# A change to a kernel

A Trainium2 kernel in raw Bass. Each change is traced through the code before it is run; then its result is given, and at the end why.

## The inputs

From the reference program:

~~~python
D_MODEL = 1024
BATCH = 1
SEQ = 256
DEPTH = 1
N_MIXERS = 2
N_ATTN_LAYERS = (DEPTH + N_MIXERS - 1) // N_MIXERS
N_FOURIER_LAYERS = DEPTH // N_MIXERS
N_DIFF_HEADS = 8
DIFF_HEAD_DIM = D_MODEL // N_DIFF_HEADS // 2
DIFF_V_DIM = 2 * DIFF_HEAD_DIM
Q_BLOCK = 128
N_FOURIER_GROUPS = 4
FOURIER_GROUP_DIM = D_MODEL // N_FOURIER_GROUPS
N_EXPERT_GROUPS = 4
EXPERTS_PER_GROUP = 4
N_EXPERTS = N_EXPERT_GROUPS * EXPERTS_PER_GROUP
EXPERT_TOP_K = 2
D_EXPERT = D_MODEL // 2
N_ADA = 6
ADA_INIT_SCALE = 0.5
EPS = 1e-6
N_ATTN_HEADS = 8
ATTN_HEAD_DIM = 64
KV_LATENT = 256
N_IDX_HEADS = 8
IDX_HEAD_DIM = 32
TOPK_MAX = 256
N_RWKV_HEADS = 8
RWKV_HEAD_DIM = 64
DECAY_LORA = 64
AAA_LORA = 64
GATE_LORA = 160
N_GROUPS = 4
EXPERTS_PER_GROUP_2 = 8
N_EXPERTS_2 = N_GROUPS * EXPERTS_PER_GROUP_2
D_EXPERT_2 = 512
TOP_K_EXPERTS = 2
NORM_EPS = 1e-6
GN_EPS = 64e-5
ATTN_W = N_ATTN_HEADS * ATTN_HEAD_DIM
RWKV_W = N_RWKV_HEADS * RWKV_HEAD_DIM
IDX_Q_W = N_IDX_HEADS * IDX_HEAD_DIM
def setup_inputs(seed=0):
    out = dict(first_inputs(seed))
    for name, value in second_inputs(seed + 1).items():
        if name != "x":
            out[name + "_2"] = value
    return out
def setup_inputs(seed=0):
    import zlib
    import numpy as np
    out = dict(_drawn_inputs(seed))
    spreads = {}
    factors = {'norm_mix': 6.666,
     'norm_ffn': 4.158,
     'attn_lam_q1': 3.155,
     'attn_lam_k1': 102.712,
     'attn_lam_q2': 6.639,
     'attn_lam_k2': 8.0,
     'attn_subln': 4.716,
     'router_group_b': 8.0,
     'router_expert_b': 7.964,
     'mix_norm_g_2': 4.313,
     'kv_norm_g_2': 28.621,
     'q_norm_g_2': 30.375,
     'k_norm_g_2': 32.938,
     'rwkv_w2_2': 5.41,
     'rwkv_a0_2': 7.459,
     'rwkv_k_k_2': 200.0,
     'rwkv_k_a_2': 8.0,
     'rwkv_ln_w_2': 200.0,
     'rwkv_ln_b_2': 197.439,
     'moe_norm_g_2': 14.388,
     'router_expert_bias_2': 32.474,
     'rwkv_w0_2': 2.686}
    for name, (base, spread) in spreads.items():
        noise = np.random.default_rng([zlib.crc32(name.encode()), seed]).standard_normal(out[name].shape)
        drawn = base * np.exp(spread * noise) if base else spread * noise
        out[name] = __import__('jax').numpy.asarray(drawn.astype(out[name].dtype))
    for name, factor in factors.items():
        out[name] = (out[name] * factor).astype(out[name].dtype)
    return out
~~~

## The kernel

This version passes the check below. Parts that the changes do not touch are left out, as marked.

~~~python
import math
from contextlib import ExitStack
import numpy as np
import concourse.bass as bass
from concourse import mybir
F32 = mybir.dt.float32
I32 = mybir.dt.int32
ALU = mybir.AluOpType
ACT = mybir.ActivationFunctionType
X = mybir.AxisListType.X
P = 128
S = 256
D = 1024
NT = S // P
KC = D // P
EPS = 1e-6
CELL = 4096
# ... lines 18 to 27 left out
    at, out = 0, {}
# ... lines 29 to 32 left out
def build(nc, inp, out, debug=None, until=99):
    ctx = ExitStack()
    with ctx:
# ... lines 36 to 38 left out
        def sem(name):
            if name not in sems:
                sems[name] = nc.alloc_semaphore(name)
            return sems[name]
# ... lines 43 to 62 left out
        side = sb("side", 2 * CELL)
        acc = sb("acc", 6 * D)
# ... lines 65 to 69 left out
        ident = sb("ident", P)
        ones = sb("ones", P)
        before = sb("before", P)
# ... lines 73 to 89 left out
        ps = [ctx.enter_context(nc.psum_tensor(f"ps{i}", [P, 512], F32)) for i in range(8)]
# ... lines 91 to 198 left out
        def gate_out2(act, i, bank):
            act.wait_ge(sem("g2_psum"), i + 1)
            act.activation(g_b[:, i // 2, i % 2 * 512:(i % 2 + 1) * 512], bank[:, :], ACT.Copy).then_inc(sem("g2_out"), 1)
# ... lines 202 to 238 left out
        def rms_scalar(act, n, scr, ready, apart=False):
            def square(t):
                act.wait_ge(sem(ready[0]), ready[1 + t])
                act.activation(scr[:, t * D:(t + 1) * D], x3[:, t, :], ACT.Square,
                               accum_out=small[:, 8 + t:9 + t]).then_inc(sem("ssq"), 1)
# ... lines 244 to 288 left out
        def hT_scalar(act, n):
            act.wait_ge(sem("modc_ready"), (1, 2, 3, 4)[n])
            for c in HT_SCALAR:
                act.wait_ge(sem("hT_psum"), 4 * n + c // 2 + 1)
                dst, src, scale, shift = hT_args(n, c)
                act.activation(dst, src, ACT.Identity, scale=scale, bias=shift).then_inc(sem("hT_done_a"), 1)
# ... lines 295 to 327 left out
        def router_scalar(act, k):
            act.wait_ge(sem("part_psum"), k + 1)
            act.activation(part_logits, ps[0][:, 0:S], ACT.Copy).then_inc(sem("part_out"), 1)
# ... lines 331 to 377 left out
        def start_pool(pool):
            p_step(pool.memset(ident[:, :], 0.0))
            pool.affine_select(out=ident[:, :], in_=ident[:, :], compare_op=ALU.not_equal, fill=1.0, base=0,
                               pattern=[[-1, P]], channel_multiplier=1).then_inc(sem("ident"), 1)
# ... lines 382 to 392 left out
        def start_tensor(pe):
            pe.wait_ge(sem("ident"), 1)
            pe.wait_ge(sem("c_loaded"), 32)
            pe.transpose(ps[2][:, 0:16], rowsC, ident[0:16, 0:16]).then_inc(sem("c_psum"), 1)
# ... lines 397 to 404 left out
            pe.transpose(ps[0][:, 0:P], rowsA, ident[:, :]).then_inc(sem("colsA_psum"), 1)
# ... lines 406 to 411 left out
        def start_scalar(act):
# ... lines 413 to 416 left out
            act.activation(rows_0, ps[1][:, :], ACT.Copy).then_inc(sem("rows_0"), 1)
# ... lines 418 to 424 left out
        H = 8
# ... lines 426 to 468 left out
        if True:
# ... lines 470 to 492 left out
            def attention_tensor(pe):
# ... lines 494 to 516 left out
                def scores(u):
                    h, t = u // NT, u % NT
                    if t == 0:
                        pe.wait_ge(sem("qk_out"), h + 1)
                    if u >= 2:
                        pe.wait_ge(sem("att_biased"), u - 1)
                    for w in range(2):
                        last = pe.matmul(ps[2 * (u % 2) + w][:, 0:S], qkT[w * 64:(w + 1) * 64, 0, h, t * P:(t + 1) * P],
                                         qkT[w * 64:(w + 1) * 64, 1, h, :], start=True, stop=True)
                    last.then_inc(sem("att_scores"), 1)
                def turn(u):
                    pe.wait_ge(sem("att_a"), u + 1)
                    if u:
                        pe.wait_ge(sem("att_aT"), u)
                    for k in range(2):
                        last = pe.transpose(ps[4][:, k * P:(k + 1) * P], sS[:, u % 3, k * P:(k + 1) * P], ident[:, :])
                    last.then_inc(sem("att_aT_psum"), 1)
                def av(u):
                    h = u // NT
                    pe.wait_ge(sem("att_aT"), u + 1)
                    pe.wait_ge(sem("v_out"), h + 1)
                    if u:
                        pe.wait_ge(sem("att_o"), u)
                    for k in range(2):
                        last = pe.matmul(ps[5][:, 0:P], aT[:, u % 2, k * P:(k + 1) * P],
                                         v3[:, k, h * P:(h + 1) * P], start=(k == 0), stop=(k == 1))
                    last.then_inc(sem("att_av"), 1)
                hT_wait(pe, 0)
                def rows_b():
                    pe.wait_ge(sem("rowsB_loaded"), 16 * N_ROWS_B)
                    pe.transpose(ps[5][:, 0:P], rowsB, ident[:, :]).then_inc(sem("colsB_psum"), 1)
# ... lines 548 to 586 left out
            def attention_scalar(act):
                hT_scalar(act, 0)
                def exponentials(u):
                    act.wait_ge(sem("att_max"), u + 1)
                    for w in range(2):
                        x = sS[:, u % 3, w * S:(w + 1) * S]
                        act.activation(x, x, ACT.Exp, bias=st_a[:, 4 * u + w:4 * u + w + 1], scale=0.125,
                                       accum_out=st_a[:, 4 * u + 2 + w:4 * u + 3 + w]).then_inc(sem("att_exp"), 1)
                def take_turned(u):
                    act.wait_ge(sem("att_aT_psum"), u + 1)
                    act.activation(aT[:, u % 2, :], ps[4][:, 0:S], ACT.Copy).then_inc(sem("att_aT"), 1)
                def square(u):
# ... lines 599 to 602 left out
                    act.activation(unused[:, :], o3[:, t, h * P:(h + 1) * P], ACT.Square,
                                   accum_out=st_a[:, 128 + t * H + h:129 + t * H + h]).then_inc(sem("o_sq"), 1)
                for h in range(H + 1):
                    a, b = 2 * h - 2, 2 * h - 1
                    if h == 1:
                        act.wait_ge(sem("lam_sums"), 1)
                        act.activation(lam[:, 2:4], lam[:, 0:2], ACT.Exp).then_inc(sem("lam_exp"), 1)
# ... lines 610 to 619 left out
                    if h < H:
                        act.wait_ge(sem("qk_psum"), h + 1)
                        act.activation(qkT[:, :, h, :], ps[6][:, :].rearrange("p (w s) -> p w s", w=2), ACT.Copy).then_inc(
# ... lines 623 to 626 left out
                    if h < H:
                        act.wait_ge(sem("v_psum"), h + 1)
                        act.activation(v3[:, :, h * P:(h + 1) * P], ps[7][:, 0:S].rearrange("p (t d) -> p t d", t=NT),
                                       ACT.Copy).then_inc(sem("v_out"), 1)
# ... lines 631 to 779 left out
        def output_scalar(act):
            for step in OT_STEPS:
                if step[0] in OT_SCALAR:
                    act.wait_ge(sem("oT_psum"), OT_STEPS.index(step) + 1)
                    for c in step:
                        act.activation(oT[:, c, :], ps[4 + c // 2][:, (c % 2) * S:(c % 2 + 1) * S], ACT.Copy, scale=sub08).then_inc(
# ... lines 786 to 846 left out
        def route(k, ne, has_bg):
            EP = ne // NG
            NR = NG + ne
            W_TAB = ROUNDS * ne + 2
            bias = tmp[:, 2560:2560 + NR]
# ... lines 852 to 873 left out
            if True:
                def route_pool(pool):
                    pool.iota(prio, pattern=[[-1, 8]], base=8, channel_multiplier=0,
                              allow_small_or_imprecise_dtypes=True).then_inc(sem("prio"), 1)
                    pool.memset(acc[:, 0:2 * D], 0.0).then_inc(sem("ada2_cleared"), 1)
# ... lines 879 to 886 left out
                def route_scalar(act):
                    act.wait_ge(sem("g_shifted"), k + 1)
                    act.activation(gs, gs, ACT.Exp).then_inc(sem("g_exp"), 1)
                    act.wait_ge(sem("d12"), k + 1)
                    act.activation(d12, d12, ACT.Exp).then_inc(sem("d12_exp"), 1)
# ... lines 892 to 958 left out
        def experts_quads(afterwards):
# ... lines 960 to 1089 left out
            def quads_scalar(act):
                def take(half, count):
                    act.wait_ge(sem("q_gat_psum"), count)
                    for c in range(4 * half, 4 * half + 4):
                        last = act.activation(xg[:, c, :], (gate_ps, up_ps)[half][:, (c % 4) * P:(c % 4 + 1) * P],
                                              ACT.Identity, scale=modc[:, 2 * KC + c:2 * KC + c + 1],
                                              bias=modc[:, 3 * KC + c:3 * KC + c + 1])
# ... lines 1097 to 1105 left out
                for h in range(2):
                    act.wait_ge(sem("q_y_done"), 2 * h + 2)
                    act.activation(x3[:, 1, h * 512:(h + 1) * 512], y_ps[2 + h][:, :], ACT.Copy).then_inc(sem("x_last1"), 1)
# ... lines 1109 to 1132 left out
        def route_quads():
            k, ne, has_bg = 1, NE_MAX, False
            EP = ne // NG
            NR = NG + ne
            bias = tmp[:, 2560:2560 + NR]
# ... lines 1138 to 1157 left out
            if True:
# ... lines 1159 to 1175 left out
                def route_scalar(act):
                    act.wait_ge(sem("g_shifted"), k + 1)
                    act.activation(gs, gs, ACT.Exp).then_inc(sem("g_exp"), 1)
                    act.wait_ge(sem("d12"), k + 1)
                    act.activation(d12, d12, ACT.Exp).then_inc(sem("d12_exp"), 1)
# ... lines 1181 to 1241 left out
        def experts(k, ne, sides, afterwards):
# ... lines 1243 to 1259 left out
            def flat(e, j, par):
                if odd(e, j, par):
                    return side[:, SPARE[e] * CELL:(SPARE[e] + 1) * CELL]
                return ring[:, (3 * e + j) * CELL:(3 * e + j + 1) * CELL]
            def dst(e, j, par):
                if odd(e, j, par):
                    return side[:, SPARE[e] * CELL:(SPARE[e] + 1) * CELL].rearrange("p (c n) -> p c n", c=KC)
# ... lines 1267 to 1310 left out
            def pairs_tensor(pe):
# ... lines 1312 to 1337 left out
                def own_rows():
                    pe.wait_ge(sem("rounds" + n), 1)
                    for t in range(NT):
                        for h in range(2):
                            pe.matmul(y_ps[2 * t + h][:, :], ident[:, :], x3[:, t, h * 512:(h + 1) * 512],
# ... lines 1343 to 1349 left out
                def pair(i, par):
# ... lines 1351 to 1362 left out
                    for t in range(NT):
                        last = pe.transpose(out_ps[1][:, t * P:(t + 1) * P], ohw[:, t, :], ident[:, :])
# ... lines 1365 to 1369 left out
                    for f in range(FC):
                        last = pe.transpose(out_ps[0][:, f * P:(f + 1) * P], hid.rearrange("p (q f) -> p f q", f=FC)[:, f, :], ident[:, :])
# ... lines 1372 to 1392 left out
            def pairs_scalar(act):
                def take(half, count):
                    act.wait_ge(sem("gat_psum" + n), count)
                    for c in range(4 * half, 4 * half + 4):
                        last = act.activation(xg[:, c, :], (gate_ps, up_ps)[half][:, (c % 4) * P:(c % 4 + 1) * P],
                                              ACT.Identity, scale=modc[:, 2 * KC + c:2 * KC + c + 1],
                                              bias=modc[:, 3 * KC + c:3 * KC + c + 1])
# ... lines 1400 to 1409 left out
                for h in range(2):
                    act.wait_ge(sem("y_done" + n), 2 * h + 2)
                    act.activation(x3[:, 1, h * 512:(h + 1) * 512], y_ps[2 + h][:, :], ACT.Copy).then_inc(sem("x_new" + n), 1)
            def pairs_vector(v):
# ... lines 1414 to 1422 left out
                def body(it, side):
# ... lines 1424 to 1434 left out
                    if side is not None:
                        side(v, it)
# ... lines 1437 to 1454 left out
        def ada2_side(eng, it):
            ws, a = acc[:, 2 * D:4 * D], acc[:, 0:2 * D]
# ... lines 1457 to 1507 left out
            debug(nc, sem, locals())
            return
        give_back()
        COUNTED = {
            "pj_psum": ("pj_q", "pj_q", "pj_kv", "pj_qi", "pj_ki"),
# ... lines 1513 to 1520 stand in the diff
        }
        def at(event, n=1):
            for names in COUNTED.values():
                if event in names:
                    return [i + 1 for i, x in enumerate(names) if x == event][n - 1]
            raise KeyError(event)
        w_in = inp["w_in_2"][0]
        sq6 = acc[:, 0:1024]
        st6 = acc[:, 3584:3840]
# ... lines 1530 to 1539 left out
        LATE_SHIFT = 11
        def shifted_product(pe, m, halves=(0, 1)):
            i = 2 + m // 4 if m < 12 else 5
            o = (m % 4) * P if m < 12 else (m - 12) * P
            n = 32 if m == 14 else P
            if o == 0 and 0 in halves:
                p2_ready(pe, i)
            before_ = [x for x in range(m) if SHIFT_BANKS[x] == SHIFT_BANKS[m]]
            if before_:
                pe.wait_ge(sem("mixed_done"), before_[-1] + 1)
            for c in range(4 * halves[0], 4 * halves[-1] + 4):
                last = pe.matmul(ps[SHIFT_BANKS[m]][0:n, 0:S], p2(i)[:, c, o:o + n], hT[:, c, :], start=(c == 0), stop=(c == KC - 1))
            if 1 in halves:
                last.then_inc(sem("pj_shift"), 1)
        def shifted_own(act, m):
            n = 32 if m == 14 else P
            act.wait_ge(sem("pj_shift"), m + 1)
            act.activation(mixed[0:n, m, :], ps[SHIFT_BANKS[m]][0:n, 0:S], ACT.Copy, scale=omm[0:n, m:m + 1]).then_inc(
                sem("mixed_own"), 1)
        def shifted_before(v, m):
            n = 32 if m == 14 else P
            v.wait_ge(sem("mixed_own"), m + 1)
            a = mixed[0:n, m, 1:S]
            v.scalar_tensor_tensor(a, ps[SHIFT_BANKS[m]][0:n, 0:S - 1], colsB[0:n, MU0 + m:MU0 + m + 1], a,
                                   ALU.mult, ALU.add).then_inc(sem("mixed_done"), 1)
# ... lines 1565 to 1576 left out
        def add_head(v, u):
# ... lines 1578 to 1586 left out
            if h == 7:
                v.tensor_copy(st6[:, 200 + t:201 + t], work[:, t, 0:1]).then_inc(sem("idx_score"), 1)
# ... lines 1589 to 1597 left out
        def head_norm(v, sq, st, act_sem, who, a):
            v.wait_ge(sem(act_sem), at(who + "_sq"))
            v_step(v.tensor_reduce(st6[:, st:st + 16], sq.rearrange("p (g d) -> p g d", d=64), X, ALU.add))
            v.tensor_scalar(st6[:, st:st + 16], st6[:, st:st + 16], 1.0 / 64, EPS, ALU.mult, ALU.add).then_inc(sem("norm_vec"), 1)
            v.wait_ge(sem(act_sem), at(who + "_root"))
            v_step(v.reciprocal(st6[:, st:st + 16], st6[:, st + 16:st + 32]))
            g = a.rearrange("p (g d) -> p g d", d=64)
            v.tensor_tensor(g, g, st6[:, st:st + 16].unsqueeze(2).broadcast_to((P, 16, 64)), ALU.mult).then_inc(sem("norm_vec"), 1)
# ... lines 1606 to 1620 left out
        if True:
# ... lines 1622 to 1670 left out
            def project_tensor(pe):
# ... lines 1672 to 1705 left out
                for m in range(4):
                    for u in range(4 * m, 4 * m + 4):
                        dots(pe, u)
                    shifted_product(pe, m)
                for m in range(4, SHIFT_NOW):
                    shifted_product(pe, m)
            def project_scalar(act):
# ... lines 1713 to 1715 left out
                for t in range(NT):
                    act.wait_ge(sem("pj_psum"), at("pj_q", t + 1))
                    act.activation(q_tok[:, t, :], ps[t][:, :], ACT.Copy).then_inc(sem("pj_out"), 1)
                act.wait_ge(sem("pj_psum"), at("pj_kv", 1))
                act.activation(tmp[:, 1024:1536], ps[2][:, :], ACT.Copy).then_inc(sem("pj_out"), 1)
                act.wait_ge(sem("pj_out"), at("pj_q_out", 2))
                act.activation(acc[:, 4096:5120], tmp[:, 0:1024], ACT.Square).then_inc(sem("pj_out"), 1)
                act.wait_ge(sem("pj_out"), at("pj_kv_out", 1))
                for t in range(NT):
                    act.activation(sq6[:, t * S:(t + 1) * S], kvl[:, t, :], ACT.Square,
                                   accum_out=st6[:, t:t + 1]).then_inc(sem("pj_out"), 1)
                act.wait_ge(sem("norm_vec"), at("lat_ms", 1))
                act.activation(st6[:, 4:6], st6[:, 2:4], ACT.Sqrt).then_inc(sem("pj_out"), 1)
                act.wait_ge(sem("norm_vec"), at("q_ms", 1))
                act.activation(st6[:, 32:48], st6[:, 16:32], ACT.Sqrt).then_inc(sem("pj_out"), 1)
                act.wait_ge(sem("pj_psum"), at("pj_qi", 1))
                act.activation(tmp[:, 1536:2048], ps[3][:, :], ACT.Copy).then_inc(sem("pj_out"), 1)
                act.wait_ge(sem("pj_psum"), at("pj_ki", 1))
                act.activation(kiT, ps[4][:, 0:S], ACT.Copy).then_inc(sem("pj_out"), 1)
                act.activation(w_idx, ps[4][:, S:S + 16], ACT.Copy, scale=1.0 / 16.0).then_inc(sem("pj_out"), 1)
                act.wait_ge(sem("omm"), 1)
                act.wait_ge(sem("mixed_zero"), 1)
                for m in range(4):
                    for u in range(4 * m, 4 * m + 4):
                        relu(act, u)
                    shifted_own(act, m)
                for m in range(4, SHIFT_NOW):
                    shifted_own(act, m)
            def project_vector(v):
# ... lines 1745 to 1758 left out
                v.tensor_scalar(st6[:, 2:4], st6[:, 0:2], 1.0 / S, EPS, ALU.mult, ALU.add).then_inc(sem("norm_vec"), 1)
                v.wait_ge(sem("pj_out"), at("lat_root", 1))
                v_step(v.reciprocal(st6[:, 6:8], st6[:, 4:6]))
                v.tensor_tensor(kvl, kvl, st6[:, 6:8].unsqueeze(2).broadcast_to((P, NT, S)), ALU.mult).then_inc(sem("norm_vec"), 1)
                head_norm(v, acc[:, 4096:5120], 16, "pj_out", "q", tmp[:, 0:1024])
                for k in range(4, ADA2_CHUNKS):
# ... lines 1765 to 1768 left out
                    shifted_before(v, k - 4)
        k_tok = side[:, 0:1024].rearrange("p (t d) -> p t d", t=NT)
        vv_tok = side[:, 1024:2048].rearrange("p (t d) -> p t d", t=NT)
        qT2 = side[:, 2048:3072].rearrange("p (c s) -> p c s", c=4)
        kT2 = side[:, 3072:4096].rearrange("p (c s) -> p c s", c=4)
        latT = side[:, 4096:4608].rearrange("p (c s) -> p c s", c=2)
# ... lines 1775 to 1787 stand in the diff
        TOPK = 64
        def load_gates(sp, i):
            p2_load(sp, GATE0 + i, p2(GATE0 + i), w_cols(w_in, GA0 + i * 512, GA0 + (i + 1) * 512))
        gates_sb = p2(GATE0).rearrange("p (k t) (w n) -> p w k t n", t=NT, w=4)
        if True:
# ... lines 1793 to 1812 left out
            def sparse_tensor(pe):
                pe.wait_ge(sem("idx_relu"), 16)
                pe.wait_ge(sem("norm_vec"), at("lat_normed", 1))
                for c in range(2):
                    for t in range(NT):
                        last = pe.transpose(ps[2][:, c * S + t * P:c * S + (t + 1) * P], kvl[:, t, c * P:(c + 1) * P], ident[:, :])
                last.then_inc(sem("turn_psum"), 1)
                pe.wait_ge(sem("norm_vec"), at("q_normed", 1))
                for c in range(4):
                    for t in range(NT):
                        last = pe.transpose(ps[c // 2][:, (c % 2) * S + t * P:(c % 2) * S + (t + 1) * P],
                                            q_tok[:, t, c * P:(c + 1) * P], ident[:, :])
                last.then_inc(sem("turn_psum"), 1)
                shifted_product(pe, SHIFT_NOW)
                pe.wait_ge(sem("kv_up_loaded"), 16)
                pe.wait_ge(sem("turn_out"), at("latT_done", 2))
# ... lines 1829 to 1836 left out
                shifted_product(pe, SHIFT_NOW + 1)
                pe.wait_ge(sem("norm_vec"), at("k_normed", 1))
                pe.wait_ge(sem("turn_out"), at("qT_done", 4))
                for c in range(4):
                    for t in range(NT):
                        last = pe.transpose(ps[c // 2][:, (c % 2) * S + t * P:(c % 2) * S + (t + 1) * P],
                                            k_tok[:, t, c * P:(c + 1) * P], ident[:, :])
                last.then_inc(sem("turn_psum"), 1)
                def scores(u):
                    h, t = unit(u)
                    jo = (h % 2) * 64
                    if u == 0:
                        pe.wait_ge(sem("turn_out"), at("kT_done", 4))
                        pe.wait_ge(sem("kv_out"), 4)
                    if u >= 4:
                        pe.wait_ge(sem("sa_biased"), u - 3)
# ... lines 1853 to 1901 stand in the diff
                act.wait_ge(sem("ada2_cols_summed"), ADA2_CHUNKS)
                for i in range(4):
                    n, t = i // 2, i % 2
                    act.wait_ge(sem("kv_psum"), i + 1)
                    act.activation((k_tok, vv_tok)[n][:, t, :], ps[3 - t][:, :], ACT.Copy).then_inc(sem("kv_out"), 1)
                    if i == 1:
                        act.wait_ge(sem("kv_out"), 2)
                        act.activation(sq6, side[:, 0:1024], ACT.Square).then_inc(sem("k_act"), 1)
                act.wait_ge(sem("norm_vec"), at("k_ms", 1))
# ... lines 1911 to 1932 stand in the diff
                    v.wait_ge(sem("turn_psum"), at("lat_psum", 1))
                    for c in range(2):
                        v.tensor_scalar(latT[:, c, :], ps[2][:, c * S:(c + 1) * S], colB("kv_norm_g_2", c), None, ALU.mult).then_inc(
                            sem("turn_out"), 1)
                def turn_q():
                    v.wait_ge(sem("turn_psum"), at("q_psum", 1))
                    for c in range(4):
                        v.tensor_scalar(qT2[:, c, :], ps[c // 2][:, (c % 2) * S:(c % 2 + 1) * S], qk_cols[:, 1:2], None,
                                        ALU.mult).then_inc(sem("turn_out"), 1)
                def turn_k():
                    v.wait_ge(sem("turn_psum"), at("k_psum", 1))
                    for c in range(4):
                        v.tensor_scalar(kT2[:, c, :], ps[c // 2][:, (c % 2) * S:(c % 2 + 1) * S], colsB[:, nB + 1:nB + 2], None,
                                        ALU.mult).then_inc(sem("turn_out"), 1)
# ... lines 1947 to 1949 left out
                for r in range(TOPK // 8):
                    for t in range(NT):
                        if r == 0:
                            v.wait_ge(sem("idx_causal"), t + 1)
                        top = st6[:, 160 + 8 * t:168 + 8 * t]
                        v_step(v.max(top, work[:, t, :]))
                        v_step(v.match_replace(work[:, t, :], top, work[:, t, :], TAKEN))
                    for x in BESIDE.get(r, ()):
                        if x == "k":
                            head_norm(v, sq6, 48, "k_act", "k", side[:, 0:1024])
                        elif isinstance(x, int):
                            shifted_before(v, x)
# ... lines 1962 to 1966 left out
                shifted_before(v, 9)
                def first(u):
                    h, t = unit(u)
                    b = lg[:, u % 3, :]
                    v.wait_ge(sem("sa_scores"), u + 1)
                    if u >= 3:
                        v.wait_ge(sem("sa_exp"), u - 2)
                    v.scalar_tensor_tensor(b, dst2[:, t, :], -2.0 ** -(h + 1), ps[u % 4][:, 0:S], ALU.mult, ALU.add).then_inc(
                        sem("sa_biased"), 1)
                    v.wait_ge(sem("sa_biased"), u + 1)
# ... lines 1977 to 2002 stand in the diff
        c5 = 5 * CELL
        def ch4(a):
            return a.rearrange("p (c s) -> p c s", c=4)
        aa, LL, kk, gg = [ring[:, c5 + i * 1024:c5 + (i + 1) * 1024] for i in range(4)]
        eP, ePrev, eN, bonus, t1, t2_ = [acc[:, i * 1024:(i + 1) * 1024] for i in range(6)]
        tl = tmp[:, :].rearrange("p (w c s) -> p w c s", w=4, c=4)
        rT_, aT_, kT_, bT_ = [tmp[:, i * 1024:(i + 1) * 1024] for i in range(4)]
        toks = side[:, 0:4096].rearrange("p (w t d) -> p w t d", w=4, t=NT)
        v_tk, k_tk, b_tk, a_tk = [toks[:, i, :, :] for i in range(4)]
        tw = side[:, 4096:4352]
        sgl = side[:, 4352:4864].rearrange("p (c s) -> p c s", c=2)
# ... lines 2014 to 2017 left out
        if True:
# ... lines 2019 to 2022 left out
            def prepare_tensor(pe):
# ... lines 2024 to 2026 left out
                    last = pe.matmul(ps[c // 2][:, (c % 2) * S:(c % 2 + 1) * S], lora[0:64, c * P:(c + 1) * P], tw[0:64, :],
                                     start=True, stop=True)
                last.then_inc(sem("prep_psum"), 1)
                for c in range(4):
                    last = pe.matmul(ps[2 + c // 2][:, (c % 2) * S:(c % 2 + 1) * S], lora[64:128, c * P:(c + 1) * P],
# ... lines 2032 to 2038 stand in the diff
                                         lora[:, 512 * (k + 1) + c * P:512 * (k + 1) + (c + 1) * P], sgl[:, k, :],
                                         start=(k == 0), stop=(k == 1))
                last.then_inc(sem("prep_psum"), 1)
                pe.wait_ge(sem("prep_vec"), at("kk_sq", 1))
                for n in range(2):
# ... lines 2044 to 2046 left out
                def turn(w, src, banks, name):
                    for c in range(4):
                        for t in range(NT):
                            last = pe.transpose(ps[banks + t][:, c * P:(c + 1) * P], ch4(src)[:, c, t * P:(t + 1) * P], ident[:, :])
                    last.then_inc(sem("prep_psum"), 1)
                turn(0, ring[:, 4 * CELL + 2048:4 * CELL + 3072], 0, "v")
# ... lines 2053 to 2068 left out
                turn(1, kT_, 2, "k")
                pe.wait_ge(sem("prep_vec"), at("tilde", 2))
                pe.wait_ge(sem("prep_act"), at("gate_out", 1))
                turn(2, bT_, 4, "b")
                pe.wait_ge(sem("prep_vec"), at("tilde", 3))
                pe.wait_ge(sem("prep_act"), at("tok_out", 1))
                turn(3, aT_, 0, "a")
            def prepare_scalar(act):
                act.wait_ge(sem("mixed_done"), 15)
                act.wait_ge(sem("sa_o"), 16)
                act.activation(tw[0:64, :], mixed[0:64, 12, :], ACT.Tanh).then_inc(sem("prep_act"), 1)
                act.activation(sgl, mixed[:, 13:15, :], ACT.Sigmoid).then_inc(sem("prep_act"), 1)
                act.wait_ge(sem("prep_psum"), at("w_psum", 1))
                for c in range(4):
                    act.activation(ch4(ePrev)[:, c, :], ps[c // 2][:, (c % 2) * S:(c % 2 + 1) * S], ACT.Sigmoid,
                                   bias=colB("rwkv_w0_2", c)).then_inc(sem("prep_act"), 1)
                act.wait_ge(sem("prep_psum"), at("a_psum", 1))
                for c in range(4):
                    act.activation(ch4(aa)[:, c, :], ps[2 + c // 2][:, (c % 2) * S:(c % 2 + 1) * S], ACT.Sigmoid,
                                   bias=colB("rwkv_a0_2", c)).then_inc(sem("prep_act"), 1)
                act.wait_ge(sem("prep_psum"), at("gate_psum", 1))
                for n in range(2):
                    last = act.activation(gg[:, n * 512:(n + 1) * 512], ps[4 + n][:, :], ACT.Copy)
# ... lines 2092 to 2097 left out
                def tok(w, banks):
                    act.wait_ge(sem("prep_psum"), at("tok_psum", w + 1))
                    for t in range(NT):
                        last = act.activation(toks[:, w, t, :], ps[banks + t][:, :], ACT.Copy)
# ... lines 2102 to 2104 left out
                act.activation(eP, LL, ACT.Exp).then_inc(sem("prep_act"), 1)
                act.activation(eN, LL, ACT.Exp, scale=-1.0).then_inc(sem("prep_act"), 1)
                act.wait_ge(sem("prep_vec"), at("logprev", 1))
                act.activation(ePrev, ePrev, ACT.Exp).then_inc(sem("prep_act"), 1)
# ... lines 2109 to 2157 left out
        Gs = acc[:, 0:1024].rearrange("p (t h d) -> p t h d", t=NT, h=8)
        Yv = acc[:, 1024:2048].rearrange("p (t h d) -> p t h d", t=NT, h=8)
        y_tok = acc[:, 2048:3072].rearrange("p (t h d) -> p t h d", t=NT, h=8)
        MT = side[:, 4096:6144].rearrange("p (q c d) -> p q c d", q=4, c=NC)
        NN = ring[:, c5:c5 + 2048].rearrange("p (q c d) -> p q c d", q=4, c=NC)
        SS = side[:, 2048:4096].rearrange("p (q c d) -> p q c d", q=4, c=NC)
        W2 = [acc[:, 4096 + i * 1024:4096 + (i + 1) * 1024] for i in range(2)]
        exp_v = [side[:, 6144 + i * 512:6144 + (i + 1) * 512] for i in range(2)]
# ... lines 2166 to 2170 left out
        if True:
# ... lines 2172 to 2201 left out
            def recur_tensor(pe):
# ... lines 2203 to 2227 left out
                def steps(u):
# ... lines 2229 to 2266 left out
                    def turned():
                        pe.wait_ge(sem("i_gh"), 2 * u + 1)
                        pe.matmul(ps[B][js, 0:P], mat(b, UH)[:, 64:P], ident[:, :], start=True, stop=True).then_inc(sem("i_sol"), 1)
# ... lines 2270 to 2293 left out
            def recur_scalar(act):
                def steps(u):
                    h, t, js, q, b = inst(u)
                    B = 4 * b
                    def sq(n, dst):
                        def f():
                            act.wait_ge(sem(f"i_sq{b}"), 3 * (u // 2) + n)
                            k = 2 if n < 3 else 1
                            act.activation(mat(b, dst, k), ps[B + 2][:, 0:k * P], ACT.Copy).then_inc(sem(f"i_q{b}"), 1)
                        return f
                    def uh():
                        act.wait_ge(sem(f"i_u{b}"), u // 2 + 1)
                        act.activation(mat(b, UH)[:, 0:64], ps[B + 3][:, 0:64], ACT.Copy)
                        act.activation(Yv[:, t, h, :], ps[B + 3][:, 64:P], ACT.Copy).then_inc(sem(f"i_ud{b}"), 1)
                    def off():
                        act.wait_ge(sem(f"i_w{b}"), u // 2 + 1)
                        act.activation(mat(b, QA), ps[B + 2][:, 0:P], ACT.Copy).then_inc(sem(f"i_off{b}"), 1)
                    def turned():
                        act.wait_ge(sem("i_sol"), 4 * (u // 2) + 3 + u % 2)
                        act.activation(HT[js, 2 * q + t, :], ps[B][js, 0:P], ACT.Copy)
                    def nmap():
                        act.wait_ge(sem("i_maps"), u + 1)
                        act.wait_ge(sem("i_mdone"), u + 1)
                        act.activation(NN[js, q, 4 * t:4 * t + 4, :], ps[B + 2][js, S:2 * S].rearrange("p (c d) -> p c d", c=4),
                                       ACT.Copy).then_inc(sem("i_end"), 1)
                    return [sq(1, QB), sq(2, QA), sq(3, QB), uh, off, turned, nmap]
                act.wait_ge(sem("prep_vec"), at("bonus_done", 1))
                for c in range(4):
                    act.activation(ch4(bonus)[:, c, :], ch4(bonus)[:, c, :], ACT.Identity, bias=colB("rwkv_ln_b_2", c))
# ... lines 2323 to 2333 left out
            def recur_vector(v):
                def steps(u):
                    h, t, js, q, b = inst(u)
                    B = 4 * b
                    def first():
# ... lines 2339 to 2341 left out
                        v.tensor_tensor(mat(b, PTA), mat(b, QTA), ident[:, :], ALU.add).then_inc(sem(f"i_q{b}"), 1)
# ... lines 2343 to 2364 left out
                    def maps():
                        v.wait_ge(sem("i_maps"), u + 1)
                        v.tensor_tensor(MT[js, q, 4 * t:4 * t + 4, :], ps[B + 2][js, 0:S].rearrange("p (c d) -> p c d", c=4),
                                        ident[js, js].unsqueeze(1).broadcast_to((64, 4, 64)), ALU.add).then_inc(sem("i_mdone"), 1)
# ... lines 2369 to 2711 left out
~~~

## The check

Each version is built for the chip and then run in the instruction-level simulator with its race detector on. The run must end, and the outputs must be finite and agree with the reference within bounds. A version can fail by a data race, a semaphore race, a deadlock, NaN or inf, wrong values, a read of memory that it has not written, or a refusal by the build. The simulator fills memory that was never written with NaN and refuses most reads of bytes that still belong to an earlier tile.

## Change 1, to the kernel above

~~~diff
--- before.py
+++ after.py
@@ -1513,8 +1513,8 @@
             "pj_out": ("pj_q_out", "pj_q_out", "pj_kv_out", "q_sq", "lat_sq", "lat_sq", "lat_root", "q_root", "pj_qi_out", "pj_ki_out", "pj_ki_out"),
             "norm_vec": ("lat_ms", "lat_normed", "q_ms", "q_normed", "k_ms", "k_normed"),
             "k_act": ("k_sq", "k_root"),
-            "turn_psum": ("lat_psum", "q_psum", "k_psum", "oa_psum"),
-            "turn_out": ("latT_done", "latT_done", "qT_done", "qT_done", "qT_done", "qT_done", "kT_done", "kT_done", "kT_done", "kT_done", "oa_out"),
+            "turn_psum": ("lat_psum", "q_psum", "k_psum"),
+            "turn_out": ("latT_done", "latT_done", "qT_done", "qT_done", "qT_done", "qT_done", "kT_done", "kT_done", "kT_done", "kT_done"),
             "prep_psum": ("w_psum", "a_psum", "gate_psum", "kk_psum", "tok_psum", "bonus_psum", "tok_psum", "tok_psum", "tok_psum"),
             "prep_act": ("tanh", "sgl", "wa_out", "wa_out", "wa_out", "wa_out", "wa_out", "wa_out", "wa_out", "wa_out", "gate_out", "kk_root", "tok_out", "eP", "eN", "ePrev", "tok_out", "tok_out", "tok_out"),
             "prep_vec": ("kk_sq", "logdecay", "logprev", "rk_done", "tilde", "tilde", "tilde", "r_tilde", "bonus_done"),
@@ -1775,13 +1775,12 @@
         work = acc[:, 5120:5632].rearrange("p (t s) -> p t s", t=NT)
         drop = side[:, 5120:5632].rearrange("p (t s) -> p t s", t=NT)
         dst2 = side[:, 5632:6144].rearrange("p (t s) -> p t s", t=NT)
-        o_tok = side[:, 6144:7168].rearrange("p (t d) -> p t d", t=NT)
         oaT = side[:, 7168:8192].rearrange("p (c s) -> p c s", c=4)
         RL = 8
         rl = acc[:, 1024:1024 + RL * S].rearrange("p (b s) -> p b s", b=RL)
         lg = acc[:, 0:768].rearrange("p (b s) -> p b s", b=3)
-        ee = acc[:, 2560:3072].rearrange("p (b s) -> p b s", b=2)
-        eT = acc[:, 3072:3584].rearrange("p (b s) -> p b s", b=2)
+        ee = acc[:, 1024:2048].rearrange("p (b s) -> p b s", b=4)
+        eT = acc[:, 2048:3072].rearrange("p (b s) -> p b s", b=4)
         def unit(u):
             return 2 * (u // 4) + u % 2, u // 2 % NT
         TAKEN = -3.3e38
@@ -1853,49 +1852,46 @@
                     pe.matmul(ps[u % 4][:, 0:S], qT2[jo:jo + 64, h // 2, t * P:(t + 1) * P], kT2[jo:jo + 64, h // 2, :],
                               start=True, stop=True).then_inc(sem("sa_scores"), 1)
                 def turn(u):
-                    pe.wait_ge(sem("sa_exp"), u + 1)
+                    pe.wait_ge(sem("sa_norm"), u + 1)
                     if u >= 2:
                         pe.wait_ge(sem("sa_eT"), u - 1)
                     if u == 0:
                         pe.wait_ge(sem("kv_out"), 4)
                     for k in range(2):
-                        last = pe.transpose(ps[4 + u % 2][:, k * P:(k + 1) * P], ee[:, u % 2, k * P:(k + 1) * P], ident[:, :])
+                        last = pe.transpose(ps[4 + u % 2][:, k * P:(k + 1) * P], ee[:, u % 4, k * P:(k + 1) * P], ident[:, :])
                     last.then_inc(sem("sa_eT_psum"), 1)
-                def av(u):
-                    h = unit(u)[0]
-                    pe.wait_ge(sem("sa_eT"), u + 1)
-                    if u:
-                        pe.wait_ge(sem("sa_o"), u)
+                def av_pair(j):
+                    c, t = j // 2, j % 2
+                    pe.wait_ge(sem("sa_eT"), 2 * j + 2)
+                    if t == 0 and c:
+                        pe.wait_ge(sem("sa_o"), c)
+                    o = c % 2 * S + t * P
                     for k in range(2):
-                        last = pe.matmul(ps[6][:, 0:64], eT[:, u % 2, k * P:(k + 1) * P],
-                                         vv_tok[:, k, h * 64:(h + 1) * 64], start=(k == 0), stop=(k == 1))
+                        for w in range(2):
+                            h = 2 * c + w
+                            last = pe.matmul(ps[6][w * 64:(w + 1) * 64, o:o + P], vv_tok[:, k, h * 64:(h + 1) * 64],
+                                             eT[:, (2 * j + w) % 4, k * P:(k + 1) * P], start=(k == 0), stop=(k == 1))
                     last.then_inc(sem("sa_av"), 1)
                 for m in range(SHIFT_NOW + 2, LATE_SHIFT):
                     if m == LATE_SHIFT - 1:
                         for u in range(4):
                             scores(u)
                     shifted_product(pe, m)
-                for u in range(17):
-                    if u % 2 and u + 4 < 16:
-                        scores(u + 3)
-                        scores(u + 4)
-                    if u < 2:
-                        pe.wait_ge(sem("mixed_done"), LATE_SHIFT - 2 + u)
-                    if u < 16:
-                        turn(u)
-                    if u == 1:
+                for j in range(9):
+                    for u in (2 * j, 2 * j + 1):
+                        if u < 2:
+                            pe.wait_ge(sem("mixed_done"), LATE_SHIFT - 2 + u)
+                        if u < 16:
+                            turn(u)
+                    for u in (2 * j + 4, 2 * j + 5):
+                        if u < 16:
+                            scores(u)
+                    if j == 0:
                         pe.wait_ge(sem("mixed_done"), LATE_SHIFT)
-                    if u >= 1:
-                        av(u - 1)
-                    if u % 4 in (1, 2) and u < 16:
-                        shifted_product(pe, LATE_SHIFT + u // 4, (u % 4 - 1,))
-                pe.wait_ge(sem("sa_o"), 16)
-                pe.wait_ge(sem("sa_eT"), 16)
-                for c in range(4):
-                    for t in range(NT):
-                        last = pe.transpose(ps[4 + c // 2][:, (c % 2) * S + t * P:(c % 2) * S + (t + 1) * P],
-                                            o_tok[:, t, c * P:(c + 1) * P], ident[:, :])
-                last.then_inc(sem("turn_psum"), 1)
+                    if j < 8:
+                        shifted_product(pe, LATE_SHIFT + j // 2, (j % 2,))
+                    if j:
+                        av_pair(j - 1)
             def sparse_scalar(act):
                 shifted_own(act, SHIFT_NOW)
                 act.wait_ge(sem("ada2_rows_summed"), ADA2_CHUNKS)
@@ -1911,22 +1907,32 @@
                 act.activation(st6[:, 64:80], st6[:, 48:64], ACT.Sqrt).then_inc(sem("k_act"), 1)
                 for m in range(SHIFT_NOW + 1, LATE_SHIFT - 1):
                     shifted_own(act, m)
-                for u in range(17):
-                    if u < 16:
-                        act.wait_ge(sem("sa_max"), u + 1)
-                        if u >= 2:
-                            act.wait_ge(sem("sa_eT_psum"), u - 1)
-                        act.activation(ee[:, u % 2, :], lg[:, u % 3, :], ACT.Exp, bias=st6[:, 96 + u:97 + u],
-                                       accum_out=st6[:, 112 + u:113 + u]).then_inc(sem("sa_exp"), 1)
-                    if u == 0:
-                        shifted_own(act, LATE_SHIFT - 1)
-                    if u >= 1:
-                        act.wait_ge(sem("sa_eT_psum"), u)
-                        if u >= 3:
-                            act.wait_ge(sem("sa_av"), u - 2)
-                        act.activation(eT[:, (u - 1) % 2, :], ps[4 + (u - 1) % 2][:, 0:S], ACT.Copy).then_inc(sem("sa_eT"), 1)
+                def exponential(u):
+                    act.wait_ge(sem("sa_max"), u + 1)
+                    if u >= 4:
+                        act.wait_ge(sem("sa_eT_psum"), u - 3)
+                    act.activation(ee[:, u % 4, :], lg[:, u % 3, :], ACT.Exp, bias=st6[:, 96 + u:97 + u],
+                                   accum_out=st6[:, 112 + u:113 + u]).then_inc(sem("sa_exp"), 1)
+                def take_turned(u):
+                    act.wait_ge(sem("sa_eT_psum"), u + 1)
+                    if u >= 4:
+                        act.wait_ge(sem("sa_av"), (u - 4) // 2 + 1)
+                    act.activation(eT[:, u % 4, :], ps[4 + u % 2][:, 0:S], ACT.Copy).then_inc(sem("sa_eT"), 1)
+                def take_output(c):
+                    act.wait_ge(sem("sa_av"), 2 * c + 2)
+                    act.activation(oaT[:, c, :], ps[6][:, c % 2 * S:(c % 2 + 1) * S], ACT.Copy).then_inc(sem("sa_o"), 1)
+                exponential(0)
+                shifted_own(act, LATE_SHIFT - 1)
+                exponential(1)
+                for u in range(16):
+                    take_turned(u)
+                    if u + 2 < 16:
+                        exponential(u + 2)
                     if u % 4 == 3:
                         shifted_own(act, LATE_SHIFT + u // 4)
+                    if u % 4 == 1 and u > 4:
+                        take_output(u // 4 - 1)
+                take_output(3)
             def sparse_vector(v):
                 v_step(v.tensor_scalar(qk_cols[:, 1:2], colsB[:, nB:nB + 1], 0.125, None, ALU.mult))
                 def turn_lat():
@@ -1977,26 +1983,21 @@
                     v_step(v.tensor_reduce(st6[:, 208 + u % 2:209 + u % 2], b, X, ALU.max))
                     v.tensor_scalar(st6[:, 96 + u:97 + u], st6[:, 208 + u % 2:209 + u % 2], -1.0, None, ALU.mult).then_inc(
                         sem("sa_max"), 1)
-                def last_(u):
-                    h, t = unit(u)
-                    v.wait_ge(sem("sa_av"), u + 1)
+                def normalize(u):
+                    v.wait_ge(sem("sa_exp"), u + 1)
                     v_step(v.reciprocal(st6[:, 128 + u:129 + u], st6[:, 112 + u:113 + u]))
-                    v.tensor_scalar(o_tok[:, t, h * 64:(h + 1) * 64], ps[6][:, 0:64], st6[:, 128 + u:129 + u], None,
-                                    ALU.mult).then_inc(sem("sa_o"), 1)
+                    v.tensor_scalar(ee[:, u % 4, :], ee[:, u % 4, :], st6[:, 128 + u:129 + u], None,
+                                    ALU.mult).then_inc(sem("sa_norm"), 1)
                 first(0)
                 first(1)
                 shifted_before(v, LATE_SHIFT - 1)
-                for u in range(17):
+                for u in range(16):
+                    normalize(u)
                     if u + 2 < 16:
                         first(u + 2)
-                    if u >= 1:
-                        last_(u - 1)
-                    if u % 4 == 3:
-                        shifted_before(v, LATE_SHIFT + u // 4)
-                v.wait_ge(sem("turn_psum"), at("oa_psum", 1))
-                for c in range(4):
-                    ins = v.tensor_copy(oaT[:, c, :], ps[4 + c // 2][:, (c % 2) * S:(c % 2 + 1) * S])
-                ins.then_inc(sem("turn_out"), 1)
+                    if u % 4 == 0 and u:
+                        shifted_before(v, LATE_SHIFT + u // 4 - 1)
+                shifted_before(v, LATE_SHIFT + 3)
         C = 32
         NC = S // C
         r_, k_, v_ = [mixed[:, 4 * i:4 * i + 4, :] for i in range(3)]
@@ -2032,7 +2033,8 @@
                                      mixed[64:128, 12, :], start=True, stop=True)
                 last.then_inc(sem("prep_psum"), 1)
                 pe.wait_ge(sem("prep_act"), at("sgl", 1))
-                pe.wait_ge(sem("turn_out"), at("oa_out", 1))
+                pe.wait_ge(sem("sa_eT"), 16)
+                pe.wait_ge(sem("sa_o"), 4)
                 for c in range(4):
                     for k in range(2):
                         last = pe.matmul(ps[4 + c // 2][:, (c % 2) * S:(c % 2 + 1) * S],
~~~

### Trace

1. Inventory, in diff order.
   - `COUNTED`: `oa_psum` and `oa_out` removed.
   - Buffers: `o_tok` removed; `ee` moves to acc 1024:2048 with 4 slots; `eT` moves to acc 2048:3072 with 4 slots.
   - Tensor: `turn` waits on `sa_norm`; `av` becomes `av_pair` (out in ps[6], transposed); the loop runs 9 trips; the final `o_tok` transposes go.
   - Scalar: `exponential`, `take_turned` and `take_output` (ps[6] to `oaT`, inc `sa_o`).
   - Vector: `last_` becomes `normalize` (`ee` in place, inc `sa_norm`); the `oaT` copies go.
   - `prepare_tensor`: the wait on `oa_out` becomes `sa_eT` 16 and `sa_o` 4.

2. Buffers. `ee` 1024:2048 and `eT` 2048:3072 both lie within `rl`, 1024:3072. Does an index pass still read `rl`? `exponential(0)` needs `sa_max` 1, which `first(0)` raises after the top-k rounds; those wait on `idx_causal`. The old `ee` at 2560:3072 also lay in `rl`, but that alone would not cover 1024:2560. The lines of `add_head` are left out, yet `idx_score` is raised at head 7 on Vector, the engine that later raises `sa_max`, so Vector's consumption of `rl` precedes. `lg` 0:768 and `work` 5120:5632 are disjoint from both. `sq6` 0:1024 is disjoint too.

3. Slot reuse in `ee`. `exponential(4)` waits `sa_eT_psum` 1, which is `turn(0)` done, so slot 0 has been read. `turn(0)` waits `sa_norm` 1, and `normalize(0)` waits `sa_exp` 1. Its reciprocal is followed by `v_step` before the scale is read, which matters because the Trainium skill's VectorE page warns that a per-partition scalar read right after its writer is stale without a semaphore. `exponential(15)` waits `sa_eT_psum` 12, freeing slot 3 from u=11. Every access is ordered.

4. Slot reuse in `eT`. `take_turned(4)` needs `sa_av` 0//2+1 = 1, pair 0, which read slots 0 and 1. `take_turned(5)`: 1//2+1 = 1. `take_turned(6)`: 2. `take_turned(15)`: 11//2+1 = 6, pair 5 = units 10 and 11, slot 3. Correct.

5. `av_pair` operands. Pair j covers u = 2j, 2j+1. For j=3, `unit(6)` = head 2, t 1, and `unit(7)` = head 3, t 1; the code has c=1, t=1, h=2+w. They match. The stationary operand `vv_tok[:, k, 64 cols]` gives 64 output partitions at w*64, and the moving operand has 128 columns. Do the two interleaved groups clear each other? The PSUM page of the Trainium skill makes a first matmul clear bits over the bank by the quadrants written; w=0 covers partitions 0-63 and w=1 covers 64-127, which are different quadrants. Other column ranges hold finished groups whose data stays.

6. ps[6] between TensorE and ScalarE. `take_output(c)` waits `sa_av` 2c+2, so pairs 2c and 2c+1 are done. `av_pair(2c+2)` has t = 0 and waits `sa_o` c+1. For c=0: pairs 0 and 1, read, then `sa_o` 1, then pair 2. No read overlaps a write in that bank.

7. ps[4] and ps[5]. `turn(u)` for u >= 2 waits `sa_eT` u-1, so the bank of u-2 has been copied. `scores(u)` for u >= 4 waits `sa_biased` u-3, so unit u-4 has been read from ps[u%4]. The banks of the late shifted products come from `SHIFT_BANKS`, which is left out; their reuse waits on `mixed_done`.

8. Progress inside the phase, first trips. PE issues scores 0 to 3, then j=0: turn 0 needs `sa_norm` 1. ACT runs `exponential(0)`, `shifted_own(10)`, `exponential(1)`; Vector runs first(0), first(1), shifted_before(10), normalize(0). All resolve. Then scores 4, 5 and the half product. At j=1: turn 2 needs `sa_norm` 3, which needs `exponential(2)` (after `take_turned(0)`) and `first(2)` (after `normalize(0)`); it proceeds. Pair 0 follows. ACT at u=3 runs `shifted_own(11)`, needing `pj_shift` 12, raised at j=1.

9. Middle and last trips. ACT u=5 runs `take_output(0)`, needing `sa_av` 2, pair 1 at j=2, before which PE needs scores 8, 9 (`sa_biased` 5, 6), available from Vector. At j=3 pair 2 needs `sa_o` 1. u=9 and u=13 give `take_output(1)` and `take_output(2)`, needing `sa_av` 4 and 6, from j=4 and j=6. Pair 6 at j=7 needs `sa_o` 3. After the loop `take_output(3)` needs `sa_av` 8, from j=8. Vector's `shifted_before` at u=4, 8, 12 and after the loop makes 11 to 14, so `mixed_done` reaches 15. No cycle inside.

10. Total of `sa_o`. Before: `last_` ran for 16 units, one increment each, total 16. After: `take_output(0..3)`, one each, total 4. Who still waits on `sa_o`? `av_pair` waits 1 to 3. `prepare_tensor` waits 4 in the last hunk. `prepare_scalar` prints:
   `act.wait_ge(sem("mixed_done"), 15)`
   `act.wait_ge(sem("sa_o"), 16)`
   No hunk touches those lines; the last hunk ends in `prepare_tensor`.

11. Could anything else raise `sa_o` to 16? `sem(name)` returns one semaphore per name; the old 16 was exactly the sixteen `last_` increments, which the diff removes, and no other printed line increments it. So with `sa_o` at 4, ScalarE stops before the Tanh and never raises `prep_act`. PE then waits on `prep_act` at `sgl`, never met, and the later phases stall behind it.

12. Other removed waits. The `oaT` writer is now ACT, covered for PE by `sa_o` 4 and `sa_eT` 16. A consumer that names `oa_out` through `at` in left-out lines would raise KeyError; none is printed.

13. Weighing. The buffers, banks and slots close, and the sparse phase itself runs to its end. The fault certain on every schedule is the unaltered wait for 16 against a total of 4. The forecast is a hang at the start of `prepare_scalar`. The remaining doubt is only in lines left out.

Verdict before the run: it deadlocks (chance of passing: 3 in 100).

### Result

The version deadlocked.

~~~text
DeadlockException: Deadlock detected!
simulate(): machine quiescent with 52 timeline(s) still parked — deadlock:
  core 0 I-2638: parked on SemWait { wait: SyncWait { sync_type: semaphore, id: 111, ant_name: Some("prep_act"), wait_mode: sem_ge_imm, wait_value: Some(11), wait_reg: None }, receive_overhead_ns: 0 }
  core 0 I-2964: parked on SemWait { wait: SyncWait { sync_type: semaphore, id: 111, ant_name: Some("prep_act"), wait_mode: sem_ge_imm, wait_value: Some(18), wait_reg: None }, receive_overhead_ns: 35 }
  core 0 I-3550: parked on SemWait { wait: SyncWait { sync_type: semaphore, id: 111, ant_name: Some("prep_act"), wait_mode: sem_ge_imm, wait_value: Some(1), wait_reg: None }, receive_overhead_ns: 29 }
[cut]
~~~

## Trying a fix

Steps 10 and 11 found this fault. In the cut message, the parked waits want `prep_act` at 1 (`tanh`), 11 (`gate_out`) and 18 (third `tok_out`); `prepare_scalar` raises none while awaiting `sa_o` 16. The repair asks for the four increments that `take_output` makes.

~~~diff
--- before.py
+++ after.py
@@ -2078,5 +2078,5 @@
             def prepare_scalar(act):
                 act.wait_ge(sem("mixed_done"), 15)
-                act.wait_ge(sem("sa_o"), 16)
+                act.wait_ge(sem("sa_o"), 4)
                 act.activation(tw[0:64, :], mixed[0:64, 12, :], ACT.Tanh).then_inc(sem("prep_act"), 1)
                 act.activation(sgl, mixed[:, 13:15, :], ACT.Sigmoid).then_inc(sem("prep_act"), 1)
~~~

`sa_o` reaches 4 after pair 7, so `Tanh` can start and `prep_act` can rise. The fourth output copy follows all pairs and turns, so `ePrev` over `ee` and `eN` over `eT` overwrite finished reads. The remaining risk is in left-out lines: another wait for 16, or a Vector write in the preparation that relied on the removed wait for `oa_psum`. No printed line shows either, so a pass is likelier. Chance of passing: 83 in 100.

The patched version passed the check.

The pass confirms that the wait for 16 was the fault, and that no executed wait elsewhere needs more than four increments of `sa_o`; the patched version was not run on a chip. The patch cures the fault and gives up no part of the change. The forecast's two risks rested on left-out lines, and neither failed the check. The printed code shows no other place to mend.

## Why change 1 failed

A wait for at least a count is met only once the semaphore has reached that count. Before the change, `last_` ran for sixteen units and raised `sa_o` once in each, so the same line in `prepare_scalar` was met. A chip would hang too (not run): the Trainium skill's hang page names unsatisfiable semaphore waits as a cause.

The trace in hindsight. The forecast was right. Steps 10 and 11 decided it, and both hold on the count of `sa_o`.

Step 11's "PE then waits on `prep_act` at `sgl`" places that stop too late. The first group of matmuls printed before that wait reads `tw`, which the Tanh writes, so PE should already stop ahead of them. The wait that would hold it there is likely in the left-out opening of `prepare_tensor`, and the excerpt does not say which parked wait is PE's.

Steps 2 and 7 also leaned on left-out lines, for `add_head` and `SHIFT_BANKS`. The patched version's pass settles those doubts for the simulator. The build shows that no left-out lookup of `oa_out` was executed, which closes step 12.

To carry over. When a change alters how many times a semaphore is raised, search every wait on that name, in later phases and on every engine, and compare each value with the new total.
